# A change to a kernel

A Trainium2 kernel in Tile. Each change is traced through the code before it is run; then its result is given, and at the end why.

## The inputs

From the reference program:

~~~python
D_MODEL = 1024
BATCH = 1
SEQ = 2048
DEPTH = 2
GRID_W = 64
CTX_LEN = 256
HEAD_DIM = 64
A_HEADS = 4
A_KV_HEADS = 2
B_HEADS = 4
B_QK_DIM = HEAD_DIM // 2
C_HEADS = 4
NA_KH = 8
NA_KW = 16
S5_GROUPS = 16
S5_GROUP_CH = 16
S5_STATE = 64
S5_DT_MIN = 1e-3
S5_DT_MAX = 1e-1
A_WIDTH = A_HEADS * HEAD_DIM
A_KV_WIDTH = A_KV_HEADS * HEAD_DIM
B_WIDTH = B_HEADS * HEAD_DIM
C_WIDTH = C_HEADS * HEAD_DIM
S5_WIDTH = S5_GROUPS * S5_GROUP_CH
MIX_WIDTH = A_WIDTH + B_WIDTH + C_WIDTH + S5_WIDTH
IN_SIZES = (A_WIDTH, A_KV_WIDTH, A_KV_WIDTH, A_WIDTH,
            B_WIDTH, B_WIDTH, B_WIDTH, B_WIDTH,
            C_WIDTH, C_WIDTH, C_WIDTH, C_WIDTH,
            S5_WIDTH, S5_WIDTH)
IN_WIDTH = sum(IN_SIZES)
IN_SPLITS = tuple(int(s) for s in np.cumsum(IN_SIZES)[:-1])
Q_BLOCK = 128
ROPE_BASE = 10000.0
RMS_EPS = 1e-6
LN_EPS = 1e-5
DEEPNORM_ALPHA = (2 * DEPTH) ** 0.25
DEEPNORM_BETA = (8 * DEPTH) ** -0.25
kernel_name = "hybrid_parallel_heads_dit_block"
~~~

The reference program's inputs, by name, type and shape:

~~~text
x: float32 [1, 2048, 1024]
c: float32 [1, 1024]
ctx: float32 [1, 256, 1024]
c_ctx: float32 [1024]
w_ada: float32 [2, 1024, 3072]
b_ada: float32 [2, 3072]
w_in: float32 [2, 1024, 3328]
w_out: float32 [2, 1024, 1024]
ln_g: float32 [2, 1024]
ln_b: float32 [2, 1024]
qn_g: float32 [2, 64]
kn_g: float32 [2, 64]
lam_q1: float32 [2, 32]
lam_k1: float32 [2, 32]
lam_q2: float32 [2, 32]
lam_k2: float32 [2, 32]
subln_g: float32 [2, 64]
na_rpb: float32 [2, 4, 15, 31]
s5_a_re: float32 [2, 2, 16, 64]
s5_a_im: float32 [2, 2, 16, 64]
s5_log_dt: float32 [2, 2, 16]
s5_b_re: float32 [2, 2, 16, 64, 16]
s5_b_im: float32 [2, 2, 16, 64, 16]
s5_c_re: float32 [2, 2, 16, 16, 64]
s5_c_im: float32 [2, 2, 16, 16, 64]
s5_d: float32 [2, 256]
w_glu: float32 [2, 256, 512]
~~~

## The kernel

This version passes the check below. Parts that the changes do not touch are left out, as marked.

~~~python
import math
from contextlib import ExitStack, contextmanager
import numpy as np
import concourse.bass as bass
import concourse.tile as tile
from concourse import mybir
F32 = mybir.dt.float32
F32R = mybir.dt.float32r
I32 = mybir.dt.int32
AF = mybir.ActivationFunctionType
OP = mybir.AluOpType
AX = mybir.AxisListType
D = 1024
NK = D // 128
NLAT = 16
NCTX = 2
NT = NLAT + NCTX
DEPTH = 2
KEYS = NT * 128
# ... lines 20 to 23 left out
LCH = 16
NCH = NT * 128 // LCH
CCH = NCTX * 128 // LCH
NG = 16
SEG = 16
def ap_of(t, dims, offset=0):
    return bass.AP(tensor=t.tensor, offset=t.offset + offset, ap=[list(t.ap[0])] + [list(d) for d in dims])
ORDERED = {mybir.EngineType.DVE, mybir.EngineType.Activation}
TCKW = {"schedule_with_timeline_sim": True}
# ... lines 33 to 87 stand in the diff
    def pool(self, es, name, bufs=1, space=None):
        kw = {} if space is None else {"space": space}
        if space is None:
            kw["reuse_waits"] = "tile"
        return es.enter_context(self.tc.tile_pool(name=name, bufs=bufs, **kw))
    def consts(self):
        nc, io = self.nc, self.io
        c = self.c = self.pool(self.es, "consts")
        self.dram = self.pool(self.es, "scratch", space=bass.MemoryType.DRAM)
        self.psum = self.pool(self.es, "psum", space=bass.MemoryType.PSUM)
        jp = c.tile([128, 128], I32, name="jp")
        nc.gpsimd.iota(jp, pattern=[[1, 128]], base=0, channel_multiplier=-1)
        self.ident = c.tile([128, 128], F32, name="ident")
        nc.vector.tensor_scalar(self.ident, jp, 0.0, None, op0=OP.is_equal)
# ... lines 102 to 105 left out
        self.fold = c.tile([128, 64], F32, name="fold")
        nc.vector.tensor_add(self.fold, self.ident[:, 0:64], self.ident[:, 64:128])
        self.half = c.tile([128, 64], F32, name="half")
# ... lines 109 to 119 left out
        th = c.tile([128, NK, 2], F32, name="th")
        nc.scalar.activation(th, cc, AF.Tanh, scale=0.5)
        nc.vector.scalar_tensor_tensor(self.cs, th, 1.0, cc, op0=OP.add, op1=OP.mult)
        nc.vector.tensor_scalar(self.cs, self.cs, 0.5, None, op0=OP.mult)
        dr = self.dram
        self.hT = {(l, t): dr.tile([128, NK, 128], F32, name=f"hT{l}_{t}") for l in range(DEPTH) for t in range(NT)}
# ... lines 126 to 130 left out
    def stage(self):
        with self.tc.tile_pool(name="st", bufs=1, space=bass.MemoryType.PSUM, reuse_waits="tile") as self.st:
            yield
    def ps_s(self, i, cols=512):
        return self.st.tile([128, cols], F32, name=("sx", "sy", "sz")[i])
    def ps_r(self, cols=512):
        return self.st.tile([128, cols], F32, name="s", bufs=3)
    def ps_d(self, cols=512):
        return self.st.tile([128, cols], F32, name="d", bufs=2)
    def ps_tr(self, cols=512):
        return self.psum.tile([128, cols], F32, name="tr")
    def ps_pj(self, cols=512):
        return self.psum.tile([128, cols], F32, name="pj")
    def ps_acc(self, cols=512):
        return self.st.tile([128, cols], F32, name="acc")
    def ada(self, l, n0, n1, p, bufs):
        nc, io = self.nc, self.io
        for n in range(n0, n1):
            w = p.tile([128, NK, 128], F32, name="hT", bufs=bufs)
            nc.sync.dma_start(w, io["w_ada"][l].rearrange("(k p) n -> p k n", p=128)[:, :, n * 128:(n + 1) * 128])
            ps = self.ps_pj(2)
            for k in range(NK):
                nc.tensor.matmul(ps, w[:, k, :], self.cs[:, k, :], start=(k == 0), stop=(k == NK - 1))
            nc.vector.tensor_scalar(self.mod[l][:, n, :], ps, self.bT[l][:, n:n + 1], float(8 <= n < 16), op0=OP.add,
                                    op1=OP.add)
    def modulate(self, l, t, dst, src):
# ... lines 157 to 159 left out
        for k in range(NK):
# ... lines 161 to 163 left out
            else:
                nc.scalar.activation(dst[:, k, :], src[k], AF.Identity, bias=sh[:, k, j:j + 1],
                                     scale=sc[:, k, j:j + 1])
    def split(self, h, solo):
        nc = self.nc
        H = self.hp.tile([128, NK, 128], F32R, name="hH", bufs=2)
        L = self.hp.tile([128, NK, 128], F32R, name="hL", bufs=2)
        nc.scalar.activation(H, h, AF.Copy)
        a = 3 if solo else NK
        nc.gpsimd.tensor_tensor(L[:, :a], h[:, :a], H[:, :a], op=OP.subtract)
        if solo:
            nc.vector.tensor_tensor(L[:, a:], h[:, a:], H[:, a:], op=OP.subtract)
        return H, L
    def load_w(self, p, src, segs, ncols, width):
# ... lines 178 to 197 stand in the diff
            self.mm3k(ps, H, L, WH, WL, c0, c1, k)
    def mm3k(self, ps, H, L, WH, WL, c0, c1, k):
        nc = self.nc
        nc.tensor.matmul(ps, H[:, k, :], WH[k][:, c0:c1], start=(k == 0), stop=False)
        nc.tensor.matmul(ps, H[:, k, :], WL[k][:, c0:c1], start=False, stop=False)
        nc.tensor.matmul(ps, L[:, k, :], WH[k][:, c0:c1], start=False, stop=(k == NK - 1))
    def sweep_tiles(self, l, cols, ctx_cols):
        ts = [(t, cols if t < NLAT or l == 0 else ctx_cols) for t in list(range(NLAT, NT)) + list(range(NLAT))]
        return [(t, c) for t, c in ts if c[1] > c[0]]
    def load_h(self, l, t, first=False):
        h = self.hp.tile([128, NK, 128], F32, name="hT", bufs=2)
        self.nc.sync.dma_start(h, self.io["xT"][t] if first else self.hT[l, t])
        return h
    def sweep(self, l, segs, cols, ctx_cols, epi, first=False, solo=False):
        nc = self.nc
        ncols = sum(n for _, n in segs)
        WH, WL = self.load_w(self.wp, self.io["w_in"][l], segs, ncols, 384)
        self.ps_k = self.ps_pj
        late = ()
        for t, (c0, c1) in self.sweep_tiles(l, cols, ctx_cols):
            h = self.load_h(l, t, first)
            if first:
                self.modulate(l, t, h, [h[:, k, :] for k in range(NK)])
                nc.sync.dma_start(self.hT[l, t], h)
            H, L = self.split(h, solo)
            ps = self.ps_r() if solo else self.ps_pj()
# ... lines 224 to 308 stand in the diff
        self.nc.vector.scalar_tensor_tensor(dst, th, 1.0, src, op0=OP.add, op1=OP.mult)
    def rope(self, dst, x, nh, tab, parts, half):
        nc = self.nc
        w = parts * 2 * half
        a = self.ep.tile([128, nh * w], F32, name="sq")
        b = self.ep.tile([128, nh * w], F32, name="xq")
        cos = ap_of(tab, [[0, nh], [1, w]])
        sin = ap_of(tab, [[0, nh], [2 * half, parts], [half, 2], [1, half]], offset=w)
        sw = ap_of(x, [[w, nh], [2 * half, parts], [-half, 2], [1, half]], offset=half)
# ... lines 318 to 325 stand in the diff
                u.tile([128, nq, w], F32, name=s + "_gt"))
    def proj_a(self, l, kv, run):
        nc, io = self.nc, self.io
        nq = NT if l == 0 else NLAT
        U = dict(col=128 * kv)
        def begin():
            U["v"], U["q"], U["gt"] = self.slot(nq, "a", 128)
            U["kst"] = self.up.tile([128, KEYS], F32R, name="a_kst")
            U["k2"] = k2 = self.up.tile([128, KEYS], F32R, name="a_k2")
# ... lines 335 to 342 stand in the diff
            e = self.ep
# ... lines 344 to 381 stand in the diff
            yield "pe"
            tr = self.ps_k(128)
            nc.tensor.transpose(tr, ks.rearrange("p a b -> p (a b)"), self.ident)
            yield
            s = slice(t * 128, (t + 1) * 128)
            nc.scalar.activation(kst[:, s], tr, AF.Copy)
            nc.scalar.activation(k2[0:64, s], tr[0:64], AF.Copy)
        return U, run(l, [(128 * kv, 128), (256 + 64 * kv, 64), (512 + 128 * kv, 128), (384 + 64 * kv, 64)], (0, 384),
                      (128, 384), epi, begin)
    def proj_b(self, l, h, run):
        nc, io = self.nc, self.io
        nq = NT if l == 0 else NLAT
        U = dict(kind="b", maps=2, col=256 + 64 * h, kst=lambda m: U["k"][:, m, :])
# ... lines 395 to 436 stand in the diff
        nq = NT if l == 0 else NLAT
        U = dict(kind="c", maps=1, col=512 + 64 * h, kst=lambda m: U["k"])
        def begin():
            U["v"], U["q"], U["gt"] = self.slot(nq, s)
            if s == "a":
                U["k"] = self.up.tile([128, KEYS], F32R, name="a_kst")
                bias = self.up.tile([128, 25, 64], F32, name="a_k2")
            else:
                U["k"] = self.up.tile([128, 2, KEYS], F32R, name="b_kst")[:, 0]
                bias = self.up.tile([128, 25, 64], F32, name="b_bias")
            U["bias"], U["bin"] = bias, bin_ = bias[:, 0:16], bias[:, 16:25]
            nc.sync.dma_start(bias, io["rpb"][l][:, h])
            cm = self.ep.tile([128, 64], F32, name="cmk", bufs=1)
            nc.sync.dma_start(cm, io["cmask"])
            nc.gpsimd.tensor_tensor(bias, bias, cm[:, None, :].to_broadcast([128, 16, 64]), op=OP.add)
# ... lines 452 to 483 stand in the diff
        kst, k2, v, q, gt = (G[n] for n in ("kst", "k2", "v", "q", "gt"))
        blocks = [list(range(b * 4, b * 4 + 4)) for b in range(4)]
        if l == 0:
            blocks.append([NLAT, NLAT + 1])
        Qs = {}
        def maxima(b):
            ts = blocks[b]
            runs = RUNS if ts[0] < NLAT else RUNS[4:]
            Q = Qs[b] = [p.tile([128, 2, 512], F32R, name="Tb", bufs=4) for _ in range(2)]
            X = []
            def first(i):
                qv = q[:, ts[i], :].rearrange("p (h d) -> p h d", h=2)
                xh = p.tile([128, 2, 2, 64], F32, name="qn", bufs=4)
                xl = p.tile([128, 2, 65], F32, name="xl")
                nc.gpsimd.tensor_tensor(xh.bitcast(F32R), qv[:, :, None, :].to_broadcast([128, 2, 2, 64]),
                                        self.one[:, :, None, None].to_broadcast([128, 2, 2, 64]), op=OP.mult)
                nc.gpsimd.tensor_tensor(xl[:, :, 0:64], qv, xh[:, :, 0, :], op=OP.subtract)
                tr = self.ps_tr(256)
# ... lines 502 to 506 left out
            def last(i):
                tr = self.ps_tr(256)
# ... lines 509 to 621 left out
    def attend(self, l, G, F):
# ... lines 623 to 626 left out
        qs, R, acc = {}, {}, {}
# ... lines 628 to 630 left out
                x = pre[t] = p.tile([128, 2, 128], F32, name="qn", bufs=4)
# ... lines 632 to 659 left out
                        nc.tensor.matmul(s[:, o0:o0 + w], lt, r["ks"][:, k0:k0 + w], start=(x == 0),
                                         stop=(x == len(r["ops"]) - 1))
# ... lines 662 to 685 left out
            R[t, m] = dict(P=Ps, sm=sm, ncol=ncol, kts=kts, tiles=tiles, mm=mm, ops=ops, ks=G["kst"](m))
        def maxes(t, m):
            r = R[t, m]
            tiles, ncol, sm = r.pop("tiles"), r["ncol"], r["sm"]
# ... lines 690 to 740 left out
        def trans(t, g):
# ... lines 742 to 745 left out
            tr = r["tr", g] = self.ps_tr() if maps == 2 or g == 0 or t == steps[-1] else self.ps_s(2)
            for j, (kt, c, w) in enumerate(grp):
                nc.tensor.transpose(tr[:w, j * 128:(j + 1) * 128], r["P"](c, c + w), self.ident)
        def evac(t, g):
            grp, g0, _ = group(t, g)
# ... lines 751 to 754 left out
            tr = r.pop(("tr", g))
            full = sum(1 for x in grp if x[2] == 128)
            spans = [(128, 0, full)] if full else []
            if full < len(grp):
                spans.append((grp[-1][2], full, len(grp)))
            for w, x, y in spans:
                nc.scalar.activation(PT[:w, x:y], tr[:w, x * 128:y * 128].rearrange("p (a b) -> p a b", b=128), AF.Copy)
        def pv(t, g):
# ... lines 763 to 765 left out
            if g == 0:
                acc[t] = self.ps_acc(128)
            PT = R[t, 0].pop(("PT", g))
            for j, (kt, c, w) in enumerate(grp):
                x = g0 + j
# ... lines 771 to 782 stand in the diff
            nc.scalar.activation(yy, r["y"], AF.Copy, scale=r["sm"][:, 12:13])
            r["y"] = yy
            r["ms"] = ms = p.tile([128, 4], F32, name="yms")
            sq = p.tile([128, 64], F32, name="ytmp")
# ... lines 787 to 789 left out
        def finish(t):
            r = R.pop((t, 0))
            R.pop((t, 1), None)
            o = p.tile([128, 64], F32, name="yo")
            f = r["ms"][:, 2:3] if kind == "b" else r["sm"][:, 12:13]
            nc.vector.scalar_tensor_tensor(o, r["y"], f, G["gt"][:, t, :], op0=OP.mult, op1=OP.mult)
            nc.sync.dma_start(self.y[l, t][:, G["col"]:G["col"] + 64], o)
        def at(i, f, *a):
            if 0 <= i < n:
                f(steps[i], *a)
# ... lines 800 to 809 stand in the diff
        if maps == 1:
            prep_at(2)
            prep_at(4, prep_q)
        at(0, scores, 0)
        yield True
        for i in range(n + (3 if maps == 2 else 2)):
            if maps == 2:
                at(i, maxes, 0)
                at(i - 1, sums, 1)
                at(i, neg_max, 0)
                at(i - 1, recip, 1)
# ... lines 821 to 880 stand in the diff
                    at(1, scores, 0)
# ... lines 882 to 917 stand in the diff
        lam_init = 0.8 - 0.6 * math.exp(-0.3 * l)
        c = self.ep
        lv = c.tile([128, 4, 32], F32, name="lv", bufs=1)
        nc.sync.dma_start(lv, io["lam"][l][None].to_broadcast([128, 4, 32]))
# ... lines 922 to 930 left out
        self.sub = c.tile([128, 64], F32, name="sub", bufs=1)
        nc.sync.dma_start(self.sub, io["subln"][l][None, :].to_broadcast([128, 64]))
        nc.vector.tensor_scalar(self.sub, self.sub, 0.5 * (1.0 - lam_init), None, op0=OP.mult)
    def s5_prep(self, l):
        nc, io, dr = self.nc, self.io, self.dram
# ... lines 936 to 941 left out
        with ExitStack() as es:
# ... lines 943 to 1072 left out
            for g in range(NG):
# ... lines 1074 to 1089 left out
                tr = self.ps_d()
# ... lines 1091 to 1098 left out
                for i in range(2):
                    st, sp = (i == 0), (i == 1)
                    nc.tensor.matmul(kp[0][:16, 0:240], bb[0:64, i, g, :], Fm[0:64, i, 0:15, :], start=st, stop=sp)
                    nc.tensor.matmul(kp[1][:16, 0:240], bb[64:128, i, g, :], Fm[64:128, i, 1:16, :], start=st, stop=sp)
                for i in range(2):
                    st, sp = (i == 0), (i == 1)
                    ci = c[:, 0] if i == 0 else cni
                    nc.tensor.matmul(kp[0][:16, 240:256], bb[0:64, i, g, :], ci[0:64, g, :], start=st, stop=sp)
                    nc.tensor.matmul(kp[1][:16, 240:256], bb[64:128, i, g, :], ci[64:128, g, :], start=st, stop=sp)
                kf = p.tile([16, 496], F32, name="kf", bufs=2)
                nc.scalar.activation(kf[:, 256:496], kp[0][:16, 0:240], AF.Copy)
                nc.scalar.activation(kf[:, 0:240], kp[1][:16, 0:240], AF.Copy)
                v.tensor_tensor(kf[:, 240:256], kp[0][:16, 240:256], di[:, g, :], op=OP.add)
                v.tensor_tensor(kf[:, 240:256], kp[1][:16, 240:256], kf[:, 240:256], op=OP.add)
                nc.sync.dma_start(kd[g], kf)
            for s in range(LCH):
                nc.sync.dma_start(self.t0[l][:, s], kd[:, :, s * 16:s * 16 + 256])
    def proj_d(self, l):
# ... lines 1117 to 1123 stand in the diff
            tr = self.ps_k(256)
            for i in range(2):
                nc.tensor.transpose(tr[:, i * 128:(i + 1) * 128], u[:, i * 128:(i + 1) * 128], self.ident)
            c0 = CCH + 8 * t if t < NLAT else 8 * (t - NLAT)
            for i in range(2):
                src = ap_of(tr, [[-1, LCH], [LCH, 8]], offset=i * 128 + LCH - 1)
                nc.vector.tensor_copy(uT[i][:, :, c0:c0 + 8], src)
        self.sweep(l, [(2816, 256)], (0, 256), (0, 256), epi, first=(l == 0), solo=True)
        for g in range(NG):
            i, j = divmod(g, 8)
# ... lines 1134 to 1140 stand in the diff
                self.nc.sync.dma_start(self.dg[t], g)
            yield "pe"
        self.sweep(l, [(3072, 256)], (0, 256), (0, 0), epi, solo=True)
    def scan(self, l, p, B):
        nc, v, gp = self.nc, self.nc.vector, self.nc.gpsimd
# ... lines 1146 to 1164 left out
        def step(X, Xn, t, s, cf, b, n):
            w = n * 16
            v.tensor_tensor(t, cf, ap_of(X, [[w, 2], [w, 2], [16, n], [1, 16]]), op=OP.mult)
            v.tensor_tensor(s, t[:, 0], b, op=OP.add)
            v.tensor_tensor(ap_of(Xn, [[2 * w, 2], [w, 2], [1, w]]), ap_of(s, [[0, 2], [w, 2], [1, w]]),
                            ap_of(t, [[0, 2], [w, 2], [1, w]], offset=2 * w), op=OP.add)
# ... lines 1171 to 1179 left out
        X = tiles(NS, 1)[0]
        v.memset(X, 0.0)
        for k in range(SEG):
# ... lines 1183 to 1185 left out
            X = Xn
# ... lines 1187 to 1193 left out
        X = tiles(1, 1)[0]
        v.memset(X, 0.0)
        for g in range(NS):
            nc.scalar.activation(C[:, :, g], X[:, 0:2, 0], AF.Copy)
            if g + 1 < NS:
                Xn, t, s = tiles(1, g)
                step(X, Xn, t, s, ce[:, :, :, None, :], E[:, :, g:g + 1], 1)
                X = Xn
# ... lines 1202 to 1214 left out
        nc, io, dr = self.nc, self.io, self.dram
# ... lines 1216 to 1223 left out
                u = p.tile([128, 2, NCH], F32, name="U")
# ... lines 1225 to 1288 left out
                gs = p.tile([128, 256], F32, name="U")
# ... lines 1290 to 1299 left out
    def out_proj(self, l):
        nc, io = self.nc, self.io
        with ExitStack() as es:
# ... lines 1303 to 1323 left out
            for n, t in enumerate(tiles):
# ... lines 1325 to 1349 left out
                st = p.tile([128, 2, 6], F32, name="st")
# ... lines 1351 to 1365 left out
                def late(t=t, zn=zn):
                    hT = p.tile([128, NK, 128], F32, name="hn")
                    src = []
                    for a in range(2):
                        tr = self.ps_pj() if a else self.ps_acc()
# ... lines 1371 to 1376 left out
            if late:
                late()
    def chain(self, l, units):
        F = Fill()
        pend, old, need = None, None, {}
        with self.stage():
            self.ps_k = self.ps_pj
            with self.tc.manual_schedule(engines=ORDERED | {mybir.EngineType.PE}):
                for G, beside in units:
                    if pend is not None:
                        F.drain(pend)
                    g = self.attend(l, G(), F)
                    next(g)
                    while old is not None:
                        if next(old, None) is None:
# ... lines 1392 to 1400 stand in the diff
                for _ in old:
                    pass
                if pend is not None:
                    F.drain(pend)
    def run(self):
        self.consts()
        self.binm, self.coutm, self.t0 = {}, {}, {}
        for l in range(DEPTH):
            with ExitStack() as es:
                self.wp = self.pool(es, "wp")
                self.hp = self.pool(es, "hp")
                self.ep = self.pool(es, "ep", bufs=2)
                self.up = self.pool(es, "up")
                U = {}
                self.b_consts(l)
                def auto(solo):
                    def run(l, segs, cols, ctx_cols, epi, begin):
# ... lines 1418 to 1425 stand in the diff
                    return r
# ... lines 1427 to 1433 stand in the diff
                    next(d)
                    self.proj_dg(l)
                    next(d, None)
# ... lines 1437 to 1443 stand in the diff
                    proj("b0", auto(False))
                    self.chain(l, [unit("b0", "a1")])
                    with self.stage():
                        self.attend_a(l, U["a1"])
                    self.ps_k = self.ps_pj
                    proj("b1", auto(False))
                    self.chain(l, [unit("b1", "c0"), unit("c0", "b2"), unit("b2", "c1"), unit("c1", "b3"),
                                   unit("b3", "c2"), unit("c2", "c3", "b"), unit("c3")])
                    self.ada(l, 16, 24, self.hp, 2)
                    if l + 1 < DEPTH:
                        self.ada(l + 1, 0, 16, self.hp, 2)
            with self.stage():
                self.out_proj(l)
def hybrid_kernel(tc, io):
    with ExitStack() as es:
        net = Net(tc, io, es)
        net.run()
def _rope_tables():
    def table(half):
# ... lines 1463 to 1470 left out
        tab = np.stack([cos, sin], 1).astype(np.float32)
# ... lines 1472 to 1508 left out
    io = {k[3:]: nc.dram_tensor(k, v.shape, mybir.dt.from_np(v.dtype), kind="ExternalInput").ap()
          for k, v in arrays.items()}
# ... lines 1511 to 1515 left out
~~~

## The check

Each version is built for the chip and then run in the instruction-level simulator with its race detector on. The run must end, and the outputs must be finite and agree with the reference within bounds. A version can fail by a data race, a semaphore race, a deadlock, NaN or inf, wrong values, a read of memory that it has not written, or a refusal by the build. The simulator fills memory that was never written with NaN and refuses most reads of bytes that still belong to an earlier tile. Tile gives a tile its slot at its first write; tiles of one tag take their slots in the order in which the code first writes them, while other ready work may be reordered; a deadlock over slots is found when the kernel is built. The race detector takes semaphore waits and drains, with what follows from them, as order. Queue order serves between TensorE's matmuls and transposes, except in the row-tile case below; on another engine it does not order a compute instruction's write after an earlier compute instruction's read, whatever the distance. It also counts as data races, when nothing orders them, two engines on one PSUM bank and 32-partition quadrant, reads included; two matmuls from different row tiles of one tiling mode into one bank and quadrant; and two Pool instructions in which different Q7 cores both read or both write the same 16 partitions, the cores being counted from each operand's start partition. A wait on an engine's compute instruction covers its earlier compute instructions. Most reads of SBUF or PSUM bytes last written under another tensor's name are refused, padding included.

## Change 1, to the kernel above

~~~diff
--- before.py
+++ after.py
@@ -33,55 +33,43 @@
 NMAX = 3
 RUNS = [(i * 512, 512) for i in range(4)] + [(2048, 256)]
 class Beside:
-    def __init__(self):
-        self.mm, self.prev = False, None
-    def set(self, pe, op):
-        self.g, self.c, self.end = [pe, op], [None, None], [False, False]
+    def __init__(self, prev, *streams):
+        self.prev, self.streams = prev, streams
+        self.wait, self.end, self.mm = [None] * 3, [False] * 3, False
     def step(self, i):
-        if self.end[i]:
-            return False
-        while True:
-            if self.c[i] is not None:
-                if not self.c[i]():
+        while not self.end[i]:
+            if self.wait[i] is not None:
+                if not self.wait[i]():
                     return False
-                self.c[i] = None
+                self.wait[i] = None
             try:
-                self.c[i] = next(self.g[i])
+                self.wait[i] = next(self.streams[i])
             except StopIteration:
                 self.end[i] = True
                 return False
-            if self.c[i] is None:
+            if self.wait[i] is None:
                 return True
-    def over(self):
-        return all(self.end)
+        return False
 class Fill:
     def __init__(self):
-        self.q = []
-    def add(self, s):
-        s.prev = self.q[-1] if self.q else None
-        self.q.append(s)
-    def trim(self):
-        while self.q and self.q[0].over():
-            self.q.pop(0)
+        self.q, self.t = [], 0
+    def go(self, i, n=1):
+        done = False
+        for _ in range(n):
+            while self.q and all(self.q[0].end):
+                self.q.pop(0)
+            done = any(s.step(i) for s in self.q[:2 if i else 1])
+        return done
     def pe(self, n=1):
-        for _ in range(n):
-            self.trim()
-            if self.q and not self.q[0].step(0) and not self.q[0].end[0]:
-                while self.op():
-                    if self.q[0].step(0):
-                        break
-    def op(self, n=1):
-        r = False
-        for _ in range(n):
-            self.trim()
-            r = any(s.step(1) for s in self.q[:2])
-        return r
+        return self.go(0, n)
+    def act(self, n=1):
+        return self.go(1, n)
+    def dve(self, n=1):
+        return self.go(2, n)
     def drain(self, s):
-        while not s.over():
-            a = any(x.step(0) for x in self.q[:1])
-            b = self.op()
-            self.trim()
-            assert a or b or s.over()
+        while not all(s.end):
+            self.t += 1
+            done = [self.dve(2), self.pe(6), self.act(2)]
 class Net:
     def __init__(self, tc, io, outer):
         self.tc, self.nc, self.io, self.es = tc, tc.nc, io, outer
@@ -178,20 +166,24 @@
         nc = self.nc
         WH, WL = [], []
         for k in range(NK):
-            self.load_wk(p, src, segs, ncols, width, k, WH, WL)
+            st = []
+            self.load_wk(p, src, segs, ncols, width, k, WH, st)
+            self.sub_wk(p, ncols, width, 0, WH[k:], st, WL)
         return WH, WL
-    def load_wk(self, p, src, segs, ncols, width, k, WH, WL):
+    def load_wk(self, p, src, segs, ncols, width, k, WH, ST):
         nc = self.nc
         wh = p.tile([128, width], F32R, name=f"WH{k}")
-        wl = p.tile([128, width], F32R, name=f"WL{k}")
         st = p.tile([128, width], F32, name="wst", bufs=2)
         o = 0
         for c0, n in segs:
             nc.sync.dma_start(st[:, o:o + n], src[k * 128:(k + 1) * 128, c0:c0 + n])
             o += n
         nc.scalar.activation(wh[:, :ncols], st[:, :ncols], AF.Copy)
-        nc.vector.tensor_sub(wl[:, :ncols], st[:, :ncols], wh[:, :ncols])
         WH.append(wh)
+        ST.append(st)
+    def sub_wk(self, p, ncols, width, k, WH, ST, WL):
+        wl = p.tile([128, width], F32R, name=f"WL{len(WL)}")
+        self.nc.vector.tensor_sub(wl[:, :ncols], ST[k][:, :ncols], WH[k][:, :ncols])
         WL.append(wl)
     def mm3(self, ps, H, L, WH, WL, c0, c1):
         for k in range(NK):
@@ -224,85 +216,111 @@
             self.mm3(ps[:, c0:c1], H, L, WH, WL, c0, c1)
             for _ in late:
                 pass
-            late = epi(t, ps)
+            late = epi([t], ps)
             for x in late:
                 if x == "pe":
                     break
         for _ in late:
             pass
-    def sweep_beside(self, l, segs, cols, ctx_cols, epi, free=lambda: True, begin=lambda: None):
+    def sweep_beside(self, F, l, segs, cols, ctx_cols, epi, begin):
         ncols = sum(n for _, n in segs)
         tiles = self.sweep_tiles(l, cols, ctx_cols)
-        N = len(tiles)
-        WH, WL, split, es, rd, ready, kt, done = [], [], {}, {}, set(), set(), set(), set()
-        S = Beside()
+        per = 512 // ncols
+        groups = [tiles[i:i + per] for i in range(0, len(tiles), per)]
+        N = len(groups)
+        WH, WL, st, split, es, at = [], [], [], {}, {}, {}
+        S = Beside(F.q[-1] if F.q else None)
+        def since(*key):
+            return lambda: at.get(key, F.t) < F.t
         def pe():
-            for n, (t, (c0, c1)) in enumerate(tiles):
-                yield lambda: n in split and (n == 0 or n - 1 in rd) and (n < 2 or n - 2 in done)
-                ps = self.ps_pj()
-                H, L = split[n]
-                for k in range(NK):
-                    yield lambda: len(WH) > k
-                    self.mm3k(ps[:, c0:c1], H, L, WH, WL, c0, c1, k)
-                    if k == NK - 1:
-                        es[n] = epi(t, ps)
-                        S.mm = n == N - 1
+            for n, ts in enumerate(groups):
+                c0, c1 = ts[0][1]
+                yield lambda: n < 1 or ("read", n - 1) in at
+                yield lambda: n < 2 or ("k", n - 2) in at
+                yield lambda: n * per in split
+                ps = self.ps_pj(ncols * len(ts))
+                for i, (t, _) in enumerate(ts):
+                    yield since("split", n * per + i)
+                    H, L = split.pop(n * per + i)
+                    for k in range(NK):
+                        yield lambda: len(WL) > k
+                        self.mm3k(ps[:, i * ncols + c0:i * ncols + c1], H, L, WH, WL, c0, c1, k)
+                        at["mm", n * per + i] = F.t
+                        if k == NK - 1 and i == len(ts) - 1:
+                            S.mm = n == N - 1
+                            es[n] = epi([t for t, _ in ts], ps)
+                        yield None
+                if n:
+                    yield lambda: ("ks", n - 1) in at and ("read", n) in at
+                    next(es[n - 1])
+                    at["kt", n - 1] = F.t
                     yield None
-                if n:
-                    yield lambda: n - 1 in ready and n in rd
-                    next(es[n - 1])
-                    kt.add(n - 1)
-                    yield None
-            yield lambda: N - 1 in ready
+            yield lambda: ("ks", N - 1) in at
             next(es[N - 1])
-            kt.add(N - 1)
+            at["kt", N - 1] = F.t
             yield None
-        def load(n):
-            if n < N:
-                split[n] = self.split(self.load_h(l, tiles[n][0]), False)
-        def op():
+        def load(j):
+            split[j] = self.split(self.load_h(l, tiles[j][0]), False)
+            at["split", j] = F.t
+        def act():
             yield lambda: S.prev is None or S.prev.mm
             for k in range(NK):
-                self.load_wk(self.wp, self.io["w_in"][l], segs, ncols, 384, k, WH, WL)
+                self.load_wk(self.wp, self.io["w_in"][l], segs, ncols, 384, k, WH, st)
                 yield None
-                if k == 1:
-                    load(0)
-                    yield None
-                if k == 3:
-                    load(1)
-                    yield None
-            yield free
             begin()
-            for n in range(N):
+            for j in range(2):
+                load(j)
+                yield None
+            for n, ts in enumerate(groups):
                 yield lambda: n in es
                 e = es[n]
-                next(e)
-                rd.add(n)
+                while True:
+                    x = next(e)
+                    if ("read", n) not in at:
+                        at["read", n] = F.t
+                        yield None
+                        if n:
+                            yield lambda: ("kt", n - 1) in at
+                            for _ in es.pop(n - 1):
+                                pass
+                            at["k", n - 1] = F.t
+                    if x == "dve":
+                        break
+                    yield None
+                at["act", n] = F.t
                 yield None
-                if n:
-                    yield lambda: n - 1 in kt
-                    for _ in es.pop(n - 1):
-                        pass
-                    done.add(n - 1)
-                    yield None
-                load(n + 2)
-                yield None
-                while next(e) != "pe":
-                    yield None
-                ready.add(n)
-                yield None
-            yield lambda: N - 1 in kt
+                for j in range(n * per + 2, (n + 1) * per + 2):
+                    if j < len(tiles):
+                        load(j)
+                        yield None
+            yield lambda: ("kt", N - 1) in at
             for _ in es.pop(N - 1):
                 pass
-            done.add(N - 1)
             yield None
-        S.set(pe(), op())
+        def dve():
+            for k in range(NK):
+                yield lambda: len(st) > k
+                self.sub_wk(self.wp, ncols, 384, k, WH, st, WL)
+                yield None
+            for n in range(N):
+                yield since("act", n)
+                while next(es[n]) != "pe":
+                    at["v", n] = F.t
+                    yield None
+                    yield since("v", n)
+                at["ks", n] = F.t
+                yield None
+        S.streams = pe(), act(), dve()
         return S
     def gate_tanh(self, src, gain=None):
         nc = self.nc
-        th = self.ep.tile([128, src.shape[-1]], F32, name="gth")
+        th = self.ep.tile([128, int(np.prod(src.shape[1:]))], F32, name="gth")
+        if len(src.shape) > 2:
+            th = th.rearrange("p (t c) -> p t c", t=src.shape[1])
         nc.scalar.activation(th, src, AF.Tanh, scale=0.5)
         if gain is not None:
+            if len(src.shape) > 2:
+                gain = gain[:, None, :].to_broadcast(list(src.shape))
             nc.gpsimd.tensor_tensor(src, src, gain, op=OP.mult)
         return th
     def gates(self, dst, src, th):
@@ -318,8 +336,9 @@
         nc.vector.tensor_tensor(a.rearrange("p (h w) -> p h w", w=w), x.rearrange("p (h w) -> p h w", w=w), cos,
                                 op=OP.mult)
         nc.vector.tensor_tensor(b.rearrange("p (h q u v) -> p h q u v", h=nh, q=parts, u=2), sw, sin, op=OP.mult)
-        for d, lo, hi in dst:
+        for d, lo, hi in dst or [(a, 0, nh * w)]:
             nc.gpsimd.tensor_tensor(d, a[:, lo:hi], b[:, lo:hi], op=OP.add)
+        return a
     def slot(self, nq, s, w=64):
         u = self.up
         return (u.tile([128, NT, 64], F32, name=s + "_v"), u.tile([128, nq, w], F32, name=s + "_q"),
@@ -335,8 +354,9 @@
             nc.vector.memset(k2[64:65, :].bitcast(F32), 1.0)
             U["gain"] = gain = self.ep.tile([128, 192], F32, name="gain", bufs=1)
             nc.sync.dma_start(gain, io["qk_gain"][l][None, :].to_broadcast([128, 192]))
-        def epi(t, ps):
+        def epi(ts, ps):
             v, q, gt, kst, k2, gain = (U[n] for n in ("v", "q", "gt", "kst", "k2", "gain"))
+            t, = ts
             full = t < nq
             c0 = 0 if full else 128
             nh = (192 - c0) // 64
@@ -344,38 +364,33 @@
             pe = e.tile([128, 320], F32, name="pe")
             c1 = 320 if full else 192
             nc.scalar.activation(pe[:, c0:c1], ps[:, c0:c1], AF.Copy)
-            nc.vector.tensor_copy(v[:, t, :], ps[:, 320:384])
+            nc.scalar.activation(v[:, t, :], ps[:, 320:384], AF.Copy)
             yield
             sq = e.tile([128, 192], F32, name="sq")
             nc.scalar.activation(sq[:, c0:], pe[:, c0:192], AF.Square)
             if full:
                 th = self.gate_tanh(pe[:, 192:320])
-            yield
+            x = e.tile([128, 192], F32, name="xq")
+            nc.gpsimd.tensor_tensor(x[:, c0:], pe[:, c0:192], gain[:, c0:], op=OP.mult)
+            yield "dve"
             ss = e.tile([128, 3], F32, name="ss")
             nc.vector.tensor_reduce(ss[:, :nh], sq[:, c0:].rearrange("p (h d) -> p h d", d=64), axis=AX.X, op=OP.add)
             nc.gpsimd.tensor_scalar(ss[:, :nh], ss[:, :nh], 1.0 / 64, RMS_EPS, op0=OP.mult, op1=OP.add)
             rs = e.tile([128, 3], F32, name="rs")
             nc.gpsimd.tensor_tensor(rs[:, :nh], ss[:, :nh], self.mhalf[:, :nh], op=OP.pow)
-            if full:
-                self.gates(gt[:, t, :], pe[:, 192:320], th)
-            yield
-            x = e.tile([128, 192], F32, name="xq")
-            nc.vector.tensor_tensor(x[:, c0:].rearrange("p (h d) -> p h d", d=64),
-                                    pe[:, c0:192].rearrange("p (h d) -> p h d", d=64),
-                                    rs[:, :nh, None].to_broadcast([128, nh, 64]), op=OP.mult)
-            k = e.tile([128, 64], F32, name="kf")
             if t < NLAT:
                 tab = e.tile([128, 2, 64], F32, name="tab")
                 nc.sync.dma_start(tab, io["rope_a"][t])
-                x2 = e.tile([128, 192], F32, name="xq2")
-                nc.gpsimd.tensor_tensor(x2, x, gain, op=OP.mult)
-                yield
-                self.rope([(q[:, t, :], 0, 128), (k, 128, 192)], x2, 3, tab, 2, 16)
-            else:
-                if full:
-                    nc.gpsimd.tensor_tensor(q[:, t, :], x[:, :128], gain[:, :128], op=OP.mult)
-                nc.gpsimd.tensor_tensor(k, x[:, 128:], gain[:, 128:], op=OP.mult)
+                x = self.rope(None, x, 3, tab, 2, 16)
+            if full:
+                nc.gpsimd.tensor_tensor(q[:, t, :].rearrange("p (h d) -> p h d", d=64),
+                                        x[:, :128].rearrange("p (h d) -> p h d", d=64),
+                                        rs[:, :2, None].to_broadcast([128, 2, 64]), op=OP.mult)
+            k = e.tile([128, 64], F32, name="kf", bufs=1)
+            nc.gpsimd.tensor_tensor(k, x[:, 128:], rs[:, nh - 1:nh].to_broadcast([128, 64]), op=OP.mult)
             yield
+            if full:
+                self.gates(gt[:, t, :], pe[:, 192:320], th)
             ks = e.tile([128, 2, 64], F32, name="ks")
             nc.vector.tensor_copy(ks[:, 0, :].bitcast(F32R), k)
             nc.vector.tensor_sub(ks[:, 1, :], k, ks[:, 0, :])
@@ -395,42 +410,47 @@
         def begin():
             U["k"] = self.up.tile([128, 2, KEYS], F32R, name="b_kst")
             U["v"], U["q"], U["gt"] = self.slot(nq, "b")
-        def epi(t, ps):
+        def epi(ts, ps):
             v, q, gt, kst = (U[n] for n in ("v", "q", "gt", "k"))
+            t, n = ts[0], len(ts)
             full = t < nq
             e = self.ep
+            ps = ps[:, :n * 256].rearrange("p (t c) -> p t c", c=256)
             c0, c1 = (0, 192) if full else (64, 128)
-            pe = e.tile([128, 192], F32, name="pe")
+            pe = e.tile([128, 2, 192], F32, name="pe")[:, :n]
             if full:
-                nc.scalar.activation(pe[:, :64], ps[:, :64], AF.Copy, scale=32 ** -0.5)
-            nc.scalar.activation(pe[:, 64:c1], ps[:, 64:c1], AF.Copy)
-            nc.vector.tensor_copy(v[:, t, :], ps[:, 192:256])
+                nc.scalar.activation(pe[:, :, :64], ps[:, :, :64], AF.Copy, scale=32 ** -0.5)
+            nc.scalar.activation(pe[:, :, 64:c1], ps[:, :, 64:c1], AF.Copy)
+            nc.scalar.activation(v[:, t:t + n, :], ps[:, :, 192:256], AF.Copy)
             yield
             if full:
-                th = self.gate_tanh(pe[:, 128:192], self.sub)
-            k = e.tile([128, 64], F32, name="kf")
+                th = self.gate_tanh(pe[:, :, 128:192], self.sub)
+            yield "dve"
+            k = e.tile([128, 2, 64], F32, name="kf", bufs=1)[:, :n]
             if t < NLAT:
-                tab = e.tile([128, 2, 32], F32, name="tab")
-                nc.sync.dma_start(tab, io["rope_b"][t])
-                self.rope([(q[:, t, :], 0, 64), (k, 64, 128)], pe[:, :128], 4, tab, 2, 8)
+                tab = e.tile([128, 2, 2, 32], F32, name="tab")[:, :n]
+                nc.sync.dma_start(tab, io["rope_b"][t:t + n].rearrange("t p a w -> p t a w"))
+                for i in range(n):
+                    self.rope([(q[:, t + i, :], 0, 64), (k[:, i], 64, 128)], pe[:, i, :128], 4, tab[:, i], 2, 8)
             else:
                 if full:
-                    nc.vector.tensor_copy(q[:, t, :], pe[:, :64])
-                nc.vector.tensor_copy(k, pe[:, 64:128])
+                    nc.vector.tensor_copy(q[:, t:t + n, :], pe[:, :, :64])
+                nc.vector.tensor_copy(k, pe[:, :, 64:128])
             yield
             if full:
-                self.gates(gt[:, t, :], pe[:, 128:192], th)
+                self.gates(gt[:, t:t + n, :], pe[:, :, 128:192], th)
+            ks = e.tile([128, 2, 2, 4, 32], F32, name="ks")[:, :n]
+            k4 = k.rearrange("p t (h d) -> p (t h) d", d=32)[:, :, None, :].to_broadcast([128, 2 * n, 2, 32])
+            ks4 = ks.rearrange("p t h r d -> p (t h) r d")
+            nc.vector.tensor_copy(ks4[:, :, 0:2, :].bitcast(F32R), k4)
+            nc.vector.tensor_sub(ks4[:, :, 2:4, :], k4, ks4[:, :, 0:2, :])
+            yield "pe"
+            tr = self.ps_k(n * 256).rearrange("p (m t c) -> p m t c", m=2, t=n)
+            for i in range(n):
+                for m in range(2):
+                    nc.tensor.transpose(tr[:, m, i], ks[:, i, m], self.ident)
             yield
-            ks = e.tile([128, 2, 4, 32], F32, name="ks")
-            k4 = k.rearrange("p (h d) -> p h d", d=32)[:, :, None, :].to_broadcast([128, 2, 2, 32])
-            nc.vector.tensor_copy(ks[:, :, 0:2, :].bitcast(F32R), k4)
-            nc.vector.tensor_sub(ks[:, :, 2:4, :], k4, ks[:, :, 0:2, :])
-            yield "pe"
-            tr = self.ps_k(256)
-            for i in range(2):
-                nc.tensor.transpose(tr[:, i * 128:(i + 1) * 128], ks[:, i], self.ident)
-            yield
-            nc.scalar.activation(kst[:, :, t * 128:(t + 1) * 128], tr.rearrange("p (m n) -> p m n", m=2), AF.Copy)
+            nc.scalar.activation(kst[:, :, t * 128:(t + n) * 128], tr.rearrange("p m t c -> p m (t c)"), AF.Copy)
         return U, run(l, [(b0 + 64 * h, 64) for b0 in (768, 1024, 1536, 1280)], (0, 256), (64, 256), epi, begin)
     def proj_c(self, l, h, s, run):
         nc, io = self.nc, self.io
@@ -452,32 +472,34 @@
             nc.gpsimd.tensor_copy(bin_, bias[:, 3:12, :])
             nc.gpsimd.memset(bin_[0:64, 8, :], -BIG)
             nc.gpsimd.memset(bin_[64:128, 0, :], -BIG)
-        def epi(t, ps):
+        def epi(ts, ps):
             v, q, gt, kst = (U[n] for n in ("v", "q", "gt", "k"))
+            t, n = ts[0], len(ts)
             full = t < nq
             e = self.ep
+            ps = ps[:, :n * 256].rearrange("p (t c) -> p t c", c=256)
             c0, c1 = (0, 192) if full else (64, 128)
-            pe = e.tile([128, 192], F32, name="pe")
+            pe = e.tile([128, 2, 192], F32, name="pe")[:, :n]
             if full:
-                nc.scalar.activation(pe[:, :64], ps[:, :64], AF.Copy, scale=0.125)
-            nc.scalar.activation(pe[:, 64:c1], ps[:, 64:c1], AF.Copy)
-            nc.vector.tensor_copy(v[:, t, :], ps[:, 192:256])
-            yield
-            ks = e.tile([128, 2, 64], F32, name="ks")
-            k = pe[:, 64:128]
-            nc.vector.tensor_copy(ks[:, 0, :].bitcast(F32R), k)
-            nc.vector.tensor_sub(ks[:, 1, :], k, ks[:, 0, :])
-            if full:
-                th = self.gate_tanh(pe[:, 128:192], self.half)
+                nc.scalar.activation(q[:, t:t + n, :], ps[:, :, :64], AF.Copy, scale=0.125)
+            nc.scalar.activation(pe[:, :, 64:c1], ps[:, :, 64:c1], AF.Copy)
+            nc.scalar.activation(v[:, t:t + n, :], ps[:, :, 192:256], AF.Copy)
             yield
             if full:
-                self.gates(gt[:, t, :], pe[:, 128:192], th)
-                nc.gpsimd.tensor_copy(q[:, t, :], pe[:, 0:64])
+                th = self.gate_tanh(pe[:, :, 128:192], self.half)
+            yield "dve"
+            ks = e.tile([128, 2, 2, 64], F32, name="ks")[:, :n]
+            k = pe[:, :, 64:128]
+            nc.vector.tensor_copy(ks[:, :, 0, :].bitcast(F32R), k)
+            nc.vector.tensor_sub(ks[:, :, 1, :], k, ks[:, :, 0, :])
+            if full:
+                self.gates(gt[:, t:t + n, :], pe[:, :, 128:192], th)
             yield "pe"
-            tr = self.ps_k(128)
-            nc.tensor.transpose(tr, ks.rearrange("p a b -> p (a b)"), self.ident)
+            tr = self.ps_k(n * 128)
+            for i in range(n):
+                nc.tensor.transpose(tr[:, i * 128:(i + 1) * 128], ks[:, i].rearrange("p a b -> p (a b)"), self.ident)
             yield
-            nc.scalar.activation(kst[:, t * 128:(t + 1) * 128], tr, AF.Copy)
+            nc.scalar.activation(kst[:, t * 128:(t + n) * 128], tr, AF.Copy)
         return U, run(l, [(b0 + 64 * h, 64) for b0 in (1792, 2048, 2560, 2304)], (0, 256), (64, 256), epi, begin)
     def attend_a(self, l, G):
         nc, p = self.nc, self.ap
@@ -771,12 +793,13 @@
                 half = 0 if x == nkt - 1 and nkt % 2 else x % 2
                 nc.tensor.matmul(acc[t][half * 64:half * 64 + 64, :], G["v"][:w, kt, :], PT[:w, j, :], start=(x < 2),
                                  stop=x >= nkt - 2)
+        def ycopy(t):
+            ys = R[t, 0]["ys"] = p.tile([128, 128], F32, name="ys")
+            nc.scalar.activation(ys, acc.pop(t), AF.Copy)
         def ysum(t):
             r = R[t, 0]
-            ys = p.tile([128, 128], F32, name="ys")
-            nc.scalar.activation(ys, acc.pop(t), AF.Copy)
             r["y"] = y = self.ps_acc(64)
-            nc.tensor.matmul(y, ys, self.fold, start=True, stop=True)
+            nc.tensor.matmul(y, r["ys"], self.fold, start=True, stop=True)
         def norm(t):
             r = R[t, 0]
             yy = p.tile([128, 64], F32, name="yy")
@@ -800,10 +823,9 @@
         def prep_at(i, f=prep):
             if i % 2 == 0 and i < n:
                 f(steps[i:i + 2])
-        def pe(x=1):
-            F.pe(x)
-        def op(x=1):
-            F.op(x)
+        def half():
+            F.t += 1
+            return True
         prep_at(0, prep_q)
         prep_at(0)
         prep_at(2, prep_q)
@@ -821,60 +843,59 @@
                 at(i - 1, factor)
                 at(i - 1, combine, 0)
                 at(i - 3, finish)
+                F.dve()
                 at(i, exp, 0, 0)
                 at(i, scores, 1, 0)
                 at(i - 2, trans, 2)
                 at(i, exp, 0, 1)
                 at(i, scores, 1, 1)
-                op()
-                pe()
+                F.pe()
                 at(i - 2, evac, 2)
                 at(i - 2, trans, 3)
                 at(i, exp, 0, 2)
                 at(i, scores, 1, 2)
-                pe()
+                F.pe(2)
                 at(i - 2, evac, 3)
-                op()
                 at(i - 2, pv, 2)
                 at(i - 2, trans, 4)
                 at(i - 2, evac, 4)
-                pe()
-                op()
+                F.pe()
                 at(i - 2, pv, 3)
                 prep_at(i + 1)
                 prep_at(i + 3, prep_q)
-                pe()
-                op()
+                F.act()
+                F.pe()
                 at(i - 2, pv, 4)
-                pe()
-                at(i - 2, ysum)
-                yield True
+                at(i - 2, ycopy)
+                F.act()
+                F.pe(2)
+                yield half()
                 at(i, maxes, 1)
                 at(i, sums, 0)
                 at(i, neg_max, 1)
                 at(i, recip, 0)
                 at(i - 1, combine, 1)
+                F.dve()
                 at(i, exp, 1, 0)
                 at(i + 1, scores, 0, 0)
+                at(i - 2, ysum)
                 at(i - 1, trans, 0)
                 at(i, exp, 1, 1)
                 at(i + 1, scores, 0, 1)
-                op()
-                pe()
+                F.pe()
                 at(i - 1, evac, 0)
-                at(i - 2, norm)
                 at(i - 1, trans, 1)
                 at(i, exp, 1, 2)
                 at(i + 1, scores, 0, 2)
-                pe()
-                op()
+                F.pe(2)
                 at(i - 1, evac, 1)
+                at(i - 2, norm)
+                F.act()
                 at(i - 1, pv, 0)
-                pe()
-                op()
+                F.pe(2)
+                F.act()
                 at(i - 1, pv, 1)
-                pe()
-                op()
+                F.pe(2)
             else:
                 if i == 0:
                     at(0, maxes, 0)
@@ -882,36 +903,35 @@
                 at(i, neg_max, 0)
                 at(i + 1, maxes, 0)
                 at(i - 1, recip, 0)
+                F.dve()
                 at(i, exp, 0, 0)
-                op()
                 at(i, exp, 0, 1)
-                pe(2)
+                F.pe(3)
                 at(i + 2, scores, 0)
                 at(i, sums, 0)
-                op()
-                pe(2)
-                yield True
+                F.act()
+                F.pe()
+                yield half()
                 at(i - 2, ysum)
                 at(i - 2, finish)
+                F.dve()
                 at(i - 1, trans, 0)
-                op()
-                pe()
+                F.pe()
                 at(i - 1, evac, 0)
                 at(i - 1, trans, 1)
-                op()
-                pe()
+                F.pe()
                 at(i - 1, evac, 1)
-                op()
+                F.pe()
                 at(i - 1, pv, 0)
-                pe(2)
-                op()
+                F.pe(2)
+                F.act()
                 at(i - 1, pv, 1)
-                pe()
-                op()
+                at(i - 1, ycopy)
                 prep_at(i + 3)
                 prep_at(i + 5, prep_q)
-                pe()
-                op()
+                F.pe()
+                F.act()
+            half()
             yield i < n - 1
     def b_consts(self, l):
         nc, io = self.nc, self.io
@@ -1117,7 +1137,8 @@
         nc, dr = self.nc, self.dram
         self.ud = {g: dr.tile([LCH, 16, NCH], F32, name=f"ud{l}_{g}") for g in range(NG)}
         uT = [self.up.tile([128, LCH, NCH], F32, name=n) for n in ("a_kst", "a_k2")]
-        def epi(t, ps):
+        def epi(ts, ps):
+            t, = ts
             u = self.ep.tile([128, 256], F32, name="ks")
             nc.scalar.activation(u, ps[:, :256], AF.Copy)
             yield "pe"
@@ -1134,7 +1155,8 @@
             nc.sync.dma_start(self.ud[g].rearrange("s c n -> c s n"), uT[i][j * 16:(j + 1) * 16])
     def proj_dg(self, l):
         nq = NT if l == 0 else NLAT
-        def epi(t, ps):
+        def epi(ts, ps):
+            t, = ts
             if t < nq:
                 g = self.ep.tile([128, 256], F32, name="ks")
                 self.gates(g, ps[:, :256], self.gate_tanh(ps[:, :256]))
@@ -1392,9 +1414,9 @@
                             old = None
                         else:
                             next(g)
-                    pend = beside() if beside else None
+                    pend = beside(F) if beside else None
                     if pend is not None:
-                        F.add(pend)
+                        F.q.append(pend)
                     while next(g):
                         pass
                     old = g
@@ -1418,8 +1440,8 @@
                         begin()
                         self.sweep(l, segs, cols, ctx_cols, epi, solo=solo)
                     return run
-                def beside(l, segs, cols, ctx_cols, epi, begin):
-                    return self.sweep_beside(l, segs, cols, ctx_cols, epi, begin=begin)
+                def beside(F):
+                    return lambda *a: self.sweep_beside(F, *a)
                 def proj(u, run, slot="a"):
                     f = {"a": self.proj_a, "b": self.proj_b, "c": self.proj_c}[u[0]]
                     U[u], r = f(l, int(u[1]), slot, run) if u[0] == "c" else f(l, int(u[1]), run)
@@ -1427,7 +1449,7 @@
                 with self.stage():
                     if l == 0:
                         with ExitStack() as es1:
-                            self.ada(0, 0, 16, self.pool(es1, "ad"), 4)
+                            self.ada(0, 0, 16, self.pool(es1, "ad"), 3)
                             self.s5_prep(0)
                     self.proj_d(l)
                     d = self.group_d(l)
@@ -1437,7 +1459,7 @@
                     proj("a0", auto(True))
                 with ExitStack() as es2:
                     self.ap = self.pool(es2, "ap", bufs=2)
-                    unit = lambda u, nxt=None, slot="a": (lambda: U[u], (lambda: proj(nxt, beside, slot)) if nxt else None)
+                    unit = lambda u, nxt=None, slot="a": (lambda: U[u], (lambda F: proj(nxt, beside(F), slot)) if nxt else None)
                     with self.stage():
                         self.attend_a(l, U["a0"])
                     self.ps_k = self.ps_pj
~~~

### Trace

1. The hunks, in order.
- `Beside`/`Fill`: two streams (pe, op) become three (pe, act, dve). `F.t` becomes a clock and `drain` loses its assert.
- `load_w`/`load_wk`/`sub_wk`: the subtraction leaves `load_wk`. Tags `wst` (bufs=2), `WH{k}`, `WL{k}`.
- `sweep_beside`: tiles grouped by `per = 512 // ncols`. Stream waits rewritten, tag `pj`.
- `gate_tanh`, `rope`: 3-D sources; `rope` can return `a`.
- `proj_a`: `v` copied on ScalarE, gain applied before rope, `rs` after it, `kf` bufs=1.
- `proj_b`, `proj_c`: epilogues over 1 or 2 tiles. `pe`, `ks`, `kf`, `tab` double in size.
- `attend`: `ycopy` split from `ysum`; new places for `F.pe`, `F.act`, `F.dve`.
- `proj_d`, `proj_dg`: `t, = ts`.
- `chain`, `run`: `beside(F)`; `ada` bufs 4 to 3.

2. `Beside.step`. A stream returning a lambda is re-tested until true; a yielded None ends the step with True. `F.act()` calls `step(1)` on up to two entries of `q`. `any` stops at the first that advances. With one entry and an open condition, each `F.act()` advances one step. `F.dve()` does the same on stream 2. No instruction arises from the helper itself.

3. `load_w` (plain). For k=3: `st = []`, `load_wk` appends one, and `sub_wk(p, ncols, width, 0, WH[k:], st, WL)` reads `ST[0]` and `WH[3:][0]`, which is `WH[3]`. The name is `WL{len(WL)}` = `WL3`. Each `wst` tile has its last reader traced before the next but one is written. This closes.

4. The same tags in `sweep_beside`. `act()` runs
`for k in range(NK): self.load_wk(..., k, WH, st)` then `yield None`, with no condition tying k to `len(WL)`. `dve()` runs `yield lambda: len(st) > k` and then `sub_wk`. Before the change both instructions were in one call. The question is how far loads may run ahead of subtractions with only two `wst` slots.

5. First use: `self.chain(l, [unit("b0", "a1")])`. `Fill` is new, so `prev` is None and `S.prev is None` holds. Unit b0 has `maps=2`, and for l=0 it covers 18 tiles, so trips i=0, 1 and 2 are all full on the front side. The beside is appended after `next(g)`, before trip 0's first half.

6. Calls per half, maps 2. First half: one `F.dve()` after `finish`; two `F.act()`, one after `prep_at(i + 3, prep_q)` and one after `ycopy`. Second half: one `F.dve()` after `combine`; two `F.act()`, around `pv, 0`. By hand:
- i=0, half 1: dve finds `st` empty; act gives k=0, 1.
- i=0, half 2: dve sub0; act k=2, 3.
- i=1, half 1: dve sub1; act k=4, 5.
- i=1, half 2: dve sub2; act k=6, 7.
- i=2, half 1: dve sub3.

7. Slots of `wst`: even k share one, odd k the other. `st2` needs `st0` released, so sub0; that is traced earlier. `st3` needs `st1` released, so sub1. `st4` needs sub2. `st5` needs `st3` released, which includes its reader sub3. Sub3 is traced at i=2, half 1, a full half-trip after the instructions that want `st5`. A later trace position alone is not a cycle, since DMA and VectorE can run apart; the fixed engine orders must be followed.

8. Engine orders. The chain stands under `manual_schedule(engines=ORDERED | {mybir.EngineType.PE})`, with `ORDERED` = DVE and Activation. These three keep the code's order. The ScalarE copy `nc.scalar.activation(wh[:, :ncols], st[:, :ncols], AF.Copy)` for k=5 is traced at i=1, end of half 1. Behind it on ScalarE are `exp(1, 1, 0..2)` of i=1, half 2. The Trainium skill's PSUM page calls the ScalarE and VectorE queues strict FIFO, so the chip would not pass the blocked copy either.

9. Check of sub1 and `st3` first. wh3 is traced at i=0, end of half 2. Sub1 follows `maxes(1,0)` and `sums(0,1)`, whose scores and exps were traced before wh3. No visible edge of that wait closes a cycle. Similarly for `st4` and sub2: `maxes(1,1)` uses scores traced before `F.act`. Those waits can be met.

10. Now `st5` and sub3. VectorE order at i=2, half 1 is `at(i, maxes, 0)` and its neighbours, then `F.dve()` = sub3. `maxes(2,0)` takes maxima of the scores in PSUM; its body is left out. GpSimd has no PSUM access, so a maximum over PSUM scores falls to VectorE. Those scores are `at(i + 1, scores, 0, j)` at i=1, half 2, each traced straight after `exp(i, 1, j)`. The three score parts match `ps_s`, whose names `sx`, `sy`, `sz` have one slot each in the `st` pool (`bufs=1`). If so, scores(2,0,j) wait for exp(1,1,j) to release the bank. The line picking the bank is left out.

11. A second path does not need the bank choice: `at(i - 1, sums, 1)` at i=2 precedes `F.dve()`. It handles the exponentials' sums of step 1, map 1, made by exp(1,1,*) on ScalarE. Its body is left out too; if it is a VectorE instruction it waits on ScalarE work behind wh5. `combine(1,0)`, `factor` and `recip` come after it and before sub3 as well. Both paths lead from VectorE before sub3 to exp(1,1,*).

12. Closing the ring: wh5 on ScalarE waits for the DMA into `st5`; that DMA waits for `st3`'s slot; the slot waits for sub3; sub3 is behind `maxes(2,0)`/`sums(1,1)` on VectorE; those wait for exp(1,1,*); exp(1,1,*) is behind wh5. Nothing outside breaks the ring. Could DMA reordering help? No: only the slot blocks `st5`, and st3's reader sub3 must run first. `F.pe` adds nothing here, since `split` is still empty.

13. Remaining places. `proj_a` gives `per` = 512 // 384 = 1, so `t, = ts` holds. `proj_b` gives 2: 18 tiles form 9 groups, the context pair 16, 17 first, so no group mixes context and latent. Transposes into `ps_k(512)` fill exactly one bank. `tr[:, m, i]` and `kst[:, :, t * 128:(t + n) * 128]` agree in order (m, t, c). `ks` in `proj_b` is [128, 2, 2, 4, 32]; slices 0:2 hold the rounded part and 2:4 the rest, as before.

14. Gain before rope: `rs` is constant per head, so rope commutes with it, and gain still precedes rope. For context tiles at l=1, c0=128 and nh=1, so `rs[:, 0:1]` is the key's factor. Rope for latents has nh=3 and all of `xq` written. Its inner `xq` tile `b` takes the tag's other slot, with bufs=2. Values close.

15. `ycopy` stores `r["ys"]` before `ysum` one half later; `ysum`'s `ps_acc` then follows the pop. The bank is released by the ScalarE copy. This closes.

16. Weighing: values and bank sizes look right. The certain-looking fault is the `wst` ring in the first chain, first met at k=5: loads go two per half against one subtraction per half, with two slots. It does not depend on timing, and the build's slot allocation should find it. The left-out bodies of `maxes` and `sums` leave a small doubt. Forecast: a deadlock over slots.

Verdict before the run: it deadlocks (chance of passing: 8 in 100).

### Result

The version deadlocked.

~~~text
DeadlockException: Deadlock detected!
Tile cmk_19457 (needed by I-19458, InstDMACopy from kernel.py::470) is waiting for a slot of tag 'cmk' (without tag= or offset=, a tile's tag is its name) of pool 'ep' (bufs=1); all of that tag's slots are held by cmk_14741.
Tile hT_8989 (needed by I-8990, InstDMACopy from kernel.py::201) is waiting for a slot of tag 'hT' (without tag= or offset=, a tile's tag is its name) of pool 'hp' (bufs=2); all of that tag's slots are held by hT_8626, hT_8637.
Tile tab_9697 (needed by I-9698, InstDMACopy from kernel.py::383) is waiting for a slot of tag 'tab' (without tag= or offset=, a tile's tag is its name) of pool 'ep' (bufs=2); all of that tag's slots are held by tab_9340, tab_9525.
Tile sx_8520 (needed by I-8523, InstMatmult from kernel.py::682) is waiting for a slot of tag 'sx' (without tag= or offset=, a tile's tag is its name) of pool 'st' (bufs=1); all of that tag's slots are held by sx_8470.
Tile qn_9066 (needed by I-9067, InstTensorTensor from kernel.py::664) is waiting for a slot of tag 'qn' (without tag= or offset=, a tile's tag is its name) of pool 'ap' (bufs=4); all of that tag's slots are held by qn_8487, qn_8490, qn_8777, qn_8780.
Tile wst_8501 (needed by I-8502, InstDMACopy from kernel.py::179) is waiting for a slot of tag 'wst' (without tag= or offset=, a tile's tag is its name) of pool 'wp' (bufs=2); all of that tag's slots are held by wst_8450, wst_8494.
If the tiles on a line above must be live at the same time, raise bufs= for their tag or give some of them another tag.
  line 1534, in kernel: with tile.TileContext(nc, **TCKW) as tc:
~~~

## Trying a fix

Steps 7 to 12 found this ring: `wst_8501` fits `st[5]`, with `wst_8450` and `wst_8494` as `st[3]` and `st[4]`; `sx_8520` behind `sx_8470` fits step 10. `act()` must trace load k only after subtraction k - 2; `dve()` cannot supply that.

~~~diff
--- before.py
+++ after.py
@@ -266,4 +266,5 @@
             yield lambda: S.prev is None or S.prev.mm
             for k in range(NK):
+                yield lambda: len(WL) > k - 2
                 self.load_wk(self.wp, self.io["w_in"][l], segs, ncols, 384, k, WH, st)
                 yield None
~~~

Loads 0 and 1 pass at once; load k then follows subtraction k - 2, so each reused `wst` slot has its last reader traced earlier and the ring cannot form. `dve()` needs only `len(st) > k`, so the two conditions cannot block each other, in `drain` either. No space is added. Later `begin` and tile loads shift the pairing with the attention; `pe`, `sq`, `xq` and `pj` appear ordered by the existing keys. A hidden race or space fault remains possible. Chance of passing: 84 in 100.

The patched version passed the check.

The check passed with the gate in `act()`, which confirms that loads running ahead of subtractions caused the deadlock and that no second fault hid behind it; the patched version was not run on a chip. The patch cures the fault. The words "must trace load k only after subtraction k - 2" say more than the ring requires: loads 3 and 4 were traced ahead of subtractions 1 and 2, and by the message their tiles still got slots. Load 5 is the one that closed the ring, so the gate is sufficient but stricter than needed. It gives up the loads' lead beyond two blocks and keeps the separate `dve` stream. Subtracting inside `load_wk` again would also mend it, at the price of that split for the weights.

## Why change 1 failed

The rule comes from the code and the message: a slot is free only after its tile's last reader, and the engines listed in `manual_schedule` keep the code's order, so that reader must not stand behind work that itself waits for an instruction queued behind the one that needs the slot's next tile. Tracing the reader first, as the patch does, avoids this; a later place in the trace alone is no deadlock. Before the change `load_wk` held copy and subtraction in one call, so every block's last reader was traced before the next load.

On a chip. The build stops while the instructions are being ordered, so no program exists and nothing reaches a chip.

The trace in hindsight. Steps 6, 7, 8 and 12 decided it, and they hold. Step 15 is wrong in a detail for `maps == 1`: there `ycopy` stands at the end of one second half and `ysum` in the next trip's second half, two halves later, not one; the order it states still holds. Steps 10 and 11 rested on left-out bodies of `maxes`, `sums` and of the bank choice in `scores`; step 10 hedged with "If so". The message supports the bank reading by naming an `sx` tile that waits on another; it does not name the VectorE instruction, so that link stays likely. The second path of step 11 is neither shown nor refuted. The trace named no second fault, and the patched version met none in the check.

To carry over. When the last reader of a tile with few slots moves to a separately paced stream under manual order, count writer and reader calls per half, and check whether the blocked writer stands ahead of work that the reader's engine awaits.
